# A change to a kernel

A Trainium2 kernel in Tile. Each change is traced through the code before it is run; then its result is given, and at the end why.

## The inputs

From the reference program:

~~~python
D_MODEL = 1024
BATCH = 1
SEQ = 256
DEPTH = 1
HEAD_DIM = 64
N_DIFF_HEADS = D_MODEL // 2 // (2 * HEAD_DIM)
DIFF_WIDTH = N_DIFF_HEADS * 2 * HEAD_DIM
N_DIL_HEADS = D_MODEL // 2 // HEAD_DIM
DIL_WIDTH = N_DIL_HEADS * HEAD_DIM
MIX_WIDTH = DIFF_WIDTH + DIL_WIDTH
DIL_PATTERNS = ((128, 1), (512, 4), (2048, 16))
N_BUCKETS = 32
REL_MAX_DIST = 1024
Q_BLOCK = 128
N_EXPERTS = 16
EC_K = 2
D_FF = 256 * ((8 * D_MODEL // 3 + 255) // 256)
NORM_EPS = 1e-6
SUBLN_EPS = 1e-5
NEG = -1e30
DEPTH_2 = 2
GRID_W = 64
CTX_LEN = 256
N_MIXERS = 3
ROPE_THETA = 10000.0
LN_EPS = 1e-5
RMS_EPS = 1e-6
D_FF_2 = 4 * D_MODEL
MLA_HEADS = 8
MLA_Q_RANK = 512
MLA_KV_RANK = 256
MLA_NOPE = 128
MLA_ROPE = 64
MLA_V = 128
NA_HEADS = 16
NA_HEAD_DIM = D_MODEL // NA_HEADS
NA_WIN_ROWS = 8
NA_WIN_COLS = 16
GQA_HEAD_DIM = 128
GQA_Q_HEADS = D_MODEL // GQA_HEAD_DIM
GQA_KV_HEADS = GQA_Q_HEADS // 4
GQA_GROUP = GQA_Q_HEADS // GQA_KV_HEADS
_drawn_inputs = setup_inputs
def setup_inputs(seed=0):
    out = dict(first_inputs(seed))
    for name, value in second_inputs(seed + 1).items():
        if name != "x":
            out[name + "_2"] = value
    return out
def setup_inputs(seed=0):
    import zlib
    import numpy as np
    out = dict(_drawn_inputs(seed))
    spreads = {}
    factors = {'lam_q1': 3.134,
     'lam_q2': 8.0,
     'subln_g': 4.225,
     'norm2_g': 3.586,
     'norm_f_g': 2.85,
     'mla_q_norm_2': 8.0,
     'mla_kv_norm_2': 8.0,
     'na_b_qkv_2': 8.0,
     'na_rpb_2': 8.0}
    for name, (base, spread) in spreads.items():
        noise = np.random.default_rng([zlib.crc32(name.encode()), seed]).standard_normal(out[name].shape)
        drawn = base * np.exp(spread * noise) if base else spread * noise
        out[name] = __import__('jax').numpy.asarray(drawn.astype(out[name].dtype))
    for name, factor in factors.items():
        out[name] = (out[name] * factor).astype(out[name].dtype)
    return out
~~~

## The kernel

This version passes the check below. Parts that the changes do not touch are left out, as marked.

~~~python
import math
from contextlib import ExitStack
import numpy as np
import concourse.bass as bass
import concourse.tile as tile
from concourse import mybir
F32 = mybir.dt.float32
F32R = mybir.dt.float32r
AF = mybir.ActivationFunctionType
OP = mybir.AluOpType
AX = mybir.AxisListType
PSUM = bass.MemoryType.PSUM
DRAM = bass.MemoryType.DRAM
S = 256
D = 1024
NE = 16
CAP = 32
# ... lines 18 to 21 left out
NEG = -1e30
COLS = {}
# ... lines 24 to 41 stand in the diff
    large = 8 + (np.log(nf / np.float32(8)) / np.float32(math.log(128.0)) * np.float32(8)).astype(np.int32)
    large = np.minimum(large, 15)
    return np.where(rel > 0, 16, 0) + np.where(n < 8, n, large)
def shape_constants():
    d = np.arange(-255, 256)
    hot = np.zeros((32, 511), np.float32)
    hot[_bucket(d), np.arange(511)] = 1.0
    mult = (np.abs(d) <= 64).astype(int) + (d % 4 == 0) + (d % 16 == 0)
    add = np.zeros((12, 511), np.float32)
    add[4:] = np.where(mult > 0, np.log(np.maximum(mult, 1)), NEG).astype(np.float32)
    t = np.zeros((128, NTABS), np.float32)
    def put(name, v):
        o, w = TABS[name]
        t[:, o:o + w] = np.asarray(v, np.float32).reshape(128, w)
# ... lines 56 to 59 left out
    put("slot", np.broadcast_to(np.tile(np.arange(1, 33), 16), (128, 512)))
    sel = np.zeros((128, 2))
# ... lines 62 to 67 left out
    tok = np.arange(256)
    cos = np.zeros((256, 64), np.float32)
    sin = np.zeros((256, 64), np.float32)
    for b, pos in enumerate((tok // 64, tok % 64)):
        ang = pos.astype(np.float32)[:, None] * freqs[None]
        for half in range(2):
# ... lines 74 to 81 left out
    put("namask", np.tile(np.where(ok, 0.0, NEG)[::-1], (2, 1)))
# ... lines 83 to 89 left out
        self.next = 0
        self.tiles = {}
# ... lines 92 to 94 left out
    def pump(self):
        while self.next < len(self.items):
            key, tag, fn = self.items[self.next]
            if self.free[tag] == 0:
                return
            self.free[tag] -= 1
            self.tiles[key] = fn()
            self.tags[key] = tag
            self.next += 1
# ... lines 104 to 111 left out
def pull(gen, n=1):
    for _ in range(n):
        next(gen, None)
def drain(gen):
    for _ in gen:
        pass
class Kernel:
# ... lines 119 to 123 left out
        self.flip = 0
# ... lines 125 to 132 left out
    def copy(self, out, in_):
        self.flip ^= 1
        if self.flip:
            self.nc.scalar.copy(out, in_)
        else:
            self.nc.vector.tensor_copy(out, in_)
    def bank(self, tag, shape, name):
        if tag == "gu":
            return self.psp.tile([128, 2, 512], F32, name=name, tag=tag, bufs=2)
        return self.psp.tile(shape, F32, name=name, tag=tag, bufs=2)
    def s8(self, shape, name, dt=F32):
        return self.s8p.tile(shape, dt, name=name, tag="s8")
    def col(self, name, k):
        o, w = COLS[name]
# ... lines 147 to 155 stand in the diff
        W = w.shape[-1]
        return bass.AP(tensor=w.tensor, offset=w.offset + r0 * W + c0,
                       ap=[[W, 128], [128 * W, nk], [1, ncol]])
    def debug(self, name, ap):
        if name in self.dbg:
            self.nc.sync.dma_start(self.dbg[name], ap)
    def rstd(self, out, ssq, scale, eps):
        self.nc.scalar.activation(out, ssq, AF.Sqrt, bias=self.eps[eps], scale=scale)
        self.nc.vector.reciprocal(out, out)
    def transpose_to(self, src, k0, n, tag, name, ident=None):
        p = self.bank(tag, [128, n, 256], name)
        for k in range(n):
            for tt in range(2):
                self.nc.tensor.transpose(p[:, k, tt * 128:tt * 128 + 128],
                                         src[:, tt, (k0 + k) * 128:(k0 + k + 1) * 128],
                                         self.ident if ident is None else ident)
        return p
    def run(self):
        tc, nc = self.tc, self.nc
        with ExitStack() as es:
            self.const = es.enter_context(tc.tile_pool(name="const", bufs=1))
            self.dram = es.enter_context(tc.tile_pool(name="scratch", bufs=1, space=DRAM))
            self.psp = es.enter_context(tc.tile_pool(name="ps", bufs=1, space=PSUM))
            self.s8p = es.enter_context(tc.tile_pool(name="s8", bufs=5, side="right", reuse_waits="tile"))
            self.cwp = es.enter_context(tc.tile_pool(name="cw", bufs=4, side="right", reuse_waits="tile"))
            es.enter_context(tc.manual_schedule())
            self.setup()
            self.weight_loads()
# ... lines 184 to 191 stand in the diff
        kw = {} if side is None else {"side": side}
        return es.enter_context(self.tc.tile_pool(name=name, bufs=1, reuse_waits="tile", **kw))
    def setup(self):
        nc, a, c = self.nc, self.a, self.const
# ... lines 196 to 203 stand in the diff
        self.eps = {}
        for e in (1e-6, 1e-5):
# ... lines 206 to 208 left out
        self.idxg = c.tile([128, NE, 2], F32, name="idxg")
        self.mod0 = c.tile([128, 48, 2], F32, name="mod0")
        self.mod1 = c.tile([128, 48, 2], F32, name="mod1")
        self.modrow = [self.dram.tile([2, 2, 1024], F32, name="modrow%d" % i) for i in range(2)]
# ... lines 213 to 218 left out
    def weight_loads(self):
# ... lines 220 to 243 left out
        def mlp(who, l, q):
            add((who, "w1", l, 0), (8, 256), self.kp(a["w1"][l], 0, 8, 0, 256), q)
            for c in range(16):
# ... lines 247 to 253 stand in the diff
        mla("c", nc.gpsimd)
# ... lines 255 to 265 left out
        self.live = 0
        self.slots = []
# ... lines 268 to 270 left out
        self.slots = list(pools)
        self.slot0 = self.nconv
    def convert(self):
        nc = self.nc
        key = self.split_order[self.nconv]
        t = self.lw.take(key)
        s = (self.nconv - self.slot0) % len(self.slots)
        self.nconv += 1
        self.live += 1
        n0, n1 = t.shape[1], t.shape[2]
        n = n0 * n1
        parts = []
        for nm in ("wh", "wl"):
            x = self.slots[s].tile([128, 2048], F32R, name=nm, tag=nm + str(s), bufs=1)
            parts.append(x[:, :n].rearrange("p (a b) -> p a b", a=n0))
        h = n0 // 2
        for s in (slice(0, h), slice(h, n0)):
            nc.scalar.copy(parts[0][:, s], t[:, s])
            nc.vector.tensor_tensor(parts[1][:, s], t[:, s], parts[0][:, s].bitcast(F32), op=OP.subtract)
        self.lw.done(key)
        self.conv[key] = parts
# ... lines 292 to 298 left out
        while key not in self.conv:
# ... lines 300 to 305 left out
    def ada_prepare(self):
        nc = self.nc
# ... lines 308 to 318 stand in the diff
                              ap=[[W, 128], [128 * W, 4], [1, 512]])
                def fn(src=src):
                    t = pool.tile([128, 4, 512], F32, name="adaw", tag="adaw", bufs=nbuf)
                    q.dma_start(t, src)
# ... lines 323 to 336 stand in the diff
                for g in range(4):
# ... lines 338 to 364 stand in the diff
        sh = mod[:, kinds[0] * 8:kinds[0] * 8 + 8, who]
        sc = mod[:, kinds[1] * 8:kinds[1] * 8 + 8, who]
        t = self.cm[name]
        def col(n):
            return self.cols[:, COLS[n][0]:COLS[n][0] + 8]
# ... lines 370 to 378 left out
    def front(self, es, right):
        tc, nc, a = self.tc, self.nc, self.a
        fw = es.enter_context(tc.tile_pool(name="fw", bufs=2))
# ... lines 382 to 408 stand in the diff
        self.set_slots([fwl, fwl])
# ... lines 410 to 450 stand in the diff
            w, f = self.weight(("f", "win", i), True)
            g, part = divmod(i // 2, 3)
            h = 2 * (i % 2)
            p = self.bank("c", [128, 2, 256], "prj")
            for j in range(2):
                for k in range(8):
                    ls, rs = [t[:, k, j * 128:j * 128 + 128] for t in (w if part == 1 else hT)], \
                             [t[:, k] for t in (hT if part == 1 else w)]
# ... lines 459 to 465 stand in the diff
                nc.vector.tensor_scalar(qk[g][:, h:h + 2], p, 0.125, None, op0=OP.mult)
            elif part == 1:
# ... lines 468 to 492 left out
        def diff_a(h, qt):
            e, r = scores(h, qt, (h, h))
            nc.vector.tensor_scalar(e[:, 0], e[:, 0], r[:, 0:1], None, op0=OP.mult)
# ... lines 496 to 510 stand in the diff
            nc.scalar.activation(jk, oo, AF.Square, accum_out=ossq[:, qt, h:h + 1])
        def dil_a(i, qt):
            e, r = scores(8 + i, qt, (4 + 2 * i, 5 + 2 * i))
# ... lines 514 to 526 stand in the diff
                    c0 = 512 + (2 * i + j) * 64
# ... lines 528 to 561 stand in the diff
            for h in range(4):
# ... lines 563 to 565 left out
        for k in (4, 6, 0, 2):
            p = self.transpose_to(o, k, 2, "d", "trp2")
            self.put(oT, (slice(None), slice(k, k + 2)), p, self.col("subln", 0) if k < 4 else None)
# ... lines 569 to 610 stand in the diff
        for _ in range(CAP // 8):
# ... lines 612 to 615 left out
        for tt in range(2):
# ... lines 617 to 621 left out
        p = self.bank("d", [128, 2, NE], "pfx")
        triu = self.tab("triu")
# ... lines 624 to 630 stand in the diff
        slot = self.tab("slot").rearrange("p (e r) -> p e r", e=NE)
# ... lines 632 to 658 stand in the diff
        le = Loader({"g": 4, "d": 0})
        self.le = le
# ... lines 661 to 681 left out
        for e in range(NE):
# ... lines 683 to 685 left out
            for i in range(5):
                for jj in range(2):
# ... lines 688 to 699 stand in the diff
                for t in xs:
                    nc.tensor.matmul(p, t[:, tt, k * 128:k * 128 + 128], oh[:, tt], start=n == 0, stop=n == 3)
                    n += 1
            if k % 2:
                nc.vector.tensor_scalar(xeT[:, k], p, self.col("norm2", k), None, op0=OP.mult)
            else:
                nc.scalar.activation(xeT[:, k], p, AF.Copy, scale=self.col("norm2", k))
        self.ed = self.pool(es, "ed")
        ew = self.pool(es, "ew")
        self.sw = self.rows = self.pool(es, "sw")
        le.free["d"] = 3
        le.pump()
        ctx = self.ctx_stream()
        steps = 112
# ... lines 714 to 720 stand in the diff
                        for j in range(4):
# ... lines 722 to 730 left out
            if e == NE - 1:
                drain(ctx)
# ... lines 733 to 739 left out
            hT = ew.tile([128, 6, 128], F32, name="hT")
# ... lines 741 to 753 left out
            nc.vector.tensor_scalar(sg, self.tab("iota"), self.idxg[:, e, 0:1], self.idxg[:, e, 1:2],
                                    op0=OP.is_equal, op1=OP.mult)
# ... lines 756 to 781 left out
    def put(self, op, sl, src, scale=None, bias=None):
        nc = self.nc
        if len(op) == 1:
            o = op[0][sl]
            if scale is None:
                self.copy(o, src)
            elif bias is None:
                nc.vector.tensor_scalar(o, src, scale, None, op0=OP.mult)
            else:
                nc.vector.tensor_scalar(o, src, scale, bias, op0=OP.mult, op1=OP.add)
            return
        hi, lo = op[0][sl], op[1][sl]
        if bias is not None:
            full = self.tw.tile([128, 256], F32, name="full", tag="full", bufs=2)
            nc.scalar.activation(full, src, AF.Identity, bias=bias, scale=scale)
            nc.vector.tensor_copy(hi, full)
            nc.vector.tensor_sub(lo, full, hi.bitcast(F32))
        elif scale is not None:
            nc.scalar.activation(hi, src, AF.Copy, scale=scale)
            nc.vector.scalar_tensor_tensor(lo, src, scale, hi.bitcast(F32), op0=OP.mult, op1=OP.subtract)
        else:
            nc.scalar.copy(hi, src)
            nc.vector.tensor_sub(lo, src, hi.bitcast(F32))
    def fm(self, n, split, tag, name):
        if split:
            return [self.tw.tile([128, n, 256], F32R, name=name + p, tag=tag + p, bufs=1) for p in "hl"]
# ... lines 808 to 822 left out
        cos = self.tab("cos")[:, tt * 64:tt * 64 + 64]
        sin = self.tab("sin")[:, tt * 64:tt * 64 + 64].rearrange("p (b h f) -> p b h f", b=2, h=2)
# ... lines 825 to 834 left out
        st = self.sw.tile([128, 2], F32, name="rnst", tag="rnst", bufs=4)
        nc.scalar.activation(dst, p, AF.Square, accum_out=st[:, 0:1])
# ... lines 837 to 845 left out
        for tt in range(2):
# ... lines 847 to 857 left out
        for tt in range(2):
# ... lines 859 to 875 left out
        for tt in range(2):
# ... lines 877 to 914 left out
        scale = 192.0 ** -0.5
# ... lines 916 to 995 left out
        pend = []
# ... lines 997 to 1015 left out
        st = self.rows.tile([128, 2, 2, 6], F32, name="bst", tag="bst", bufs=1)
        mv = self.rows.tile([128, 2, 2], F32, name="bmv", tag="bmv", bufs=1)
        r = self.rows.tile([128, 2], F32, name="brs", tag="brs", bufs=1)
        for tt in range(2):
# ... lines 1020 to 1111 left out
        for tt in range(2):
# ... lines 1113 to 1144 left out
                nc.vector.tensor_scalar(dst[:, 2 * i + j], p[:, j], self.col("bqkv", part * 8 + 2 * i + j), scale,
                                        op0=OP.add, op1=OP.mult)
# ... lines 1147 to 1150 left out
    def ctx_stream(self):
        nc, a = self.nc, self.a
        s8 = self.s8
# ... lines 1154 to 1157 left out
        hT = self.fm(8, False, None, "hcT")
# ... lines 1159 to 1166 left out
        py = {}
        def bank(tt, hf):
            def fn():
                if (tt, hf) not in py:
                    py[tt, hf] = self.bank("c", [128, 512], "pyc")
                return py[tt, hf]
            return fn
# ... lines 1174 to 1180 left out
        for tt in self.proj_out([("c", "mwo", i) for i in range(4)], oT, False,
                                [[bank(tt, hf) for hf in range(2)] for tt in range(2)]):
# ... lines 1183 to 1185 left out
        drain(rn)
        hT = self.fm(8, False, None, "hcT2")
# ... lines 1188 to 1191 left out
        acc = s8([128, 2, D], "accc")
        yield from self.mlp(1, 0, hT, False, acc)
        g2 = [self.row(self.modrow[0], (2 + 1) * 1024 + hf * 512, 512, 2) for hf in range(2)]
# ... lines 1195 to 1197 left out
        nc.gpsimd.dma_start(self.ctx2, x)
        yield
# ... lines 1200 to 1206 stand in the diff
                def fn(part=part, i=i):
                    t = self.fp.tile([128, 8, 256], F32, name="fraw", tag="adaw", bufs=2)
# ... lines 1209 to 1220 left out
        hT = [self.s8([128, 8, 256], "hcT3")]
# ... lines 1222 to 1231 left out
        rt = self.rtab
        W = 127
# ... lines 1234 to 1237 left out
        bias = {}
        def load_bias(i):
            t = bb[i % 3]
            for s in range(2):
                for j in range(2):
                    nc.gpsimd.dma_start(t[64 * s:64 * s + 64, j, 4:10],
                                        bass.AP(tensor=rt.tensor,
                                                offset=rt.offset + (2 * i + j) * 15 * W + (5 - s) * W,
                                                ap=[[1, 64], [W, 6], [1, 64]]))
            m = self.tab("namask")
            nc.gpsimd.tensor_add(t[:, :, 4:10], t[:, :, 4:10],
                                 m[:, None, None, :].to_broadcast([128, 2, 6, 64]))
            bias[i] = t
# ... lines 1251 to 1282 left out
                    nc.tensor.transpose(p[:, kt], e[:, j, kt * 128:kt * 128 + 128], self.tab("flip64"))
# ... lines 1284 to 1297 left out
        pend = []
# ... lines 1299 to 1309 left out
    def tail(self, es):
        tc, nc, a = self.tc, self.nc, self.a
        self.tw = self.rows = self.pool(es, "tw")
        self.slots[2] = self.tw
        e0 = es.enter_context(ExitStack())
        self.fp = self.pool(e0, "fp")
        fill = self.filler()
        next(fill)
        x = self.x
        st = self.tw.tile([128, 2, 2], F32, name="tst", tag="tst")
        with ExitStack() as e1:
            self.sw = self.pool(e1, "mlaw")
            for tt in range(2):
                jk = self.sw.tile([128, D], F32, name="tjk", tag="tjk", bufs=1)
# ... lines 1324 to 1330 stand in the diff
            self.debug("xf", x)
            kT, v = self.s8([128, 8, 256], "kTx"), self.s8([128, 2, D], "vx")
# ... lines 1333 to 1339 left out
            n = 0
# ... lines 1341 to 1347 stand in the diff
        acc = new_acc()
        drain(self.proj_out([("x", "mwo", i) for i in range(4)], oT, True, acc))
        def finish(acc, layer, which, name, gn, bn, npull, g):
            for _ in self.resid_norm(x, [[t[:, 0], t[:, 1]] for t in acc], layer, which, 0,
                                     lambda hf: g[:, hf * 512:hf * 512 + 512]):
                pull(fill, npull)
            if name is None:
                return None
            hT = self.fm(8, True, "f", "hTx")
# ... lines 1357 to 1363 stand in the diff
            self.vbias = self.sw.tile([128, D], F32, name="vbias")
            nc.gpsimd.dma_start(self.vbias, self.row_bcast(a["na_b_qkv"], 2048, D))
            acc = new_acc()
# ... lines 1367 to 1374 left out
            drain(fill)
            qT, kT, v = self.s8([128, 8, 256], "qTn"), self.s8([128, 8, 256], "kTnx"), self.s8([128, 2, D], "vnx")
            for part, dst, scale in ((0, qT, 0.125), (1, kT, 1.0), (2, v, 1.0)):
                for i in range(4):
                    drain(self.na_proj(lambda p, i: self.weight(("x", "qkv", p, i), True), part, i, hT, dst, scale,
# ... lines 1380 to 1382 left out
        with ExitStack() as e1:
            self.sw = self.pool(e1, "naw")
            drain(self.na_attention(qT, kT, v, oT))
        g = self.row(self.modrow[1], 0, 1024, 2)
        acc = new_acc()
        drain(self.proj_out([("x", "nwo", i) for i in range(4)], oT, True, acc))
        with ExitStack() as e1:
# ... lines 1390 to 1396 left out
            drain(self.mlp(0, 1, hT, True, acc))
# ... lines 1398 to 1406 left out
def arrays(inputs):
# ... lines 1408 to 1420 left out
    col = lambda v: v.reshape(-1, 128).T
    parts = {
        "norm1": i["norm1_g"][0], "norm2": i["norm2_g"][0], "normf": i["norm_f_g"], "subln": i["subln_g"][0],
# ... lines 1424 to 1430 stand in the diff
    out.update(shape_constants())
# ... lines 1432 to 1450 left out
~~~

## The check

Each version is built for the chip and then run in the instruction-level simulator with its race detector on. The run must end, and the outputs must be finite and agree with the reference within bounds. A version can fail by a data race, a semaphore race, a deadlock, NaN or inf, wrong values, a read of memory that it has not written, or a refusal by the build. The simulator fills memory that was never written with NaN and refuses most reads of bytes that still belong to an earlier tile. Tile gives a tile its slot at its first write; tiles of one tag take their slots in the order in which the code first writes them, while other ready work may be reordered; a deadlock over slots is found when the kernel is built.

## Change 1, to the kernel above

~~~diff
--- before.py
+++ after.py
@@ -24,18 +24,19 @@
 _n = 0
 for _name, _w in [("norm1", 8), ("norm2", 8), ("normf", 8), ("subln", 1), ("qn", 4), ("kvn", 2),
                   ("l1g0", 8), ("l1b0", 8), ("l2g0", 8), ("l2b0", 8), ("l1g1", 8), ("l1b1", 8),
-                  ("bqkv", 24), ("c", 8), ("cc", 8)]:
+                  ("bqkv", 24), ("c", 8), ("cc", 8), ("adab", 96)]:
     COLS[_name] = (_n, _w)
     _n += _w
 NCOLS = _n
 TABS = {}
 _n = 0
-for _name, _w in [("ident", 128), ("iota", 256), ("sel", 2), ("cos", 128), ("sin", 128), ("namask", 64),
-                  ("flip64", 128), ("tok", 2), ("flip", 128), ("triu", 128), ("slot", 512), ("rep", 128)]:
+for _name, _w in [("ident", 128), ("sel", 2), ("cos", 128), ("sin", 128), ("namask", 64),
+                  ("flip64", 128), ("iota", 256), ("rep", 128), ("tok", 2), ("flip", 128), ("triu", 128),
+                  ("slot", 512)]:
     TABS[_name] = (_n, _w)
     _n += _w
 NTABS = _n
-NKEPT = TABS["tok"][0]
+GROUPS = [0, TABS["iota"][0], TABS["tok"][0], NTABS]
 def _bucket(rel):
     n = np.abs(rel)
     nf = np.maximum(n, 1).astype(np.float32)
@@ -147,9 +148,12 @@
         return self.cols[:, o + k:o + k + 1]
     def tab(self, name):
         o, w = TABS[name]
-        if o >= NKEPT:
-            return self.tabs2[:, o - NKEPT:o - NKEPT + w]
-        return self.tabs[:, o:o + w]
+        g = max(i for i in range(3) if GROUPS[i] <= o)
+        return self.tabs[g][:, o - GROUPS[g]:o - GROUPS[g] + w]
+    def load_tabs(self, g, pool, q):
+        n0, n1 = GROUPS[g:g + 2]
+        self.tabs[g] = pool.tile([128, n1 - n0], F32, name="tabs%d" % g)
+        q.dma_start(self.tabs[g], self.a["c_tabs"][:, n0:n1])
     def row_bcast(self, src, off, n):
         return bass.AP(tensor=src.tensor, offset=src.offset + off, ap=[[0, 128], [1, n]])
     def kp(self, w, r0, nk, c0, ncol):
@@ -184,8 +188,8 @@
             right = es.enter_context(ExitStack())
             with ExitStack() as ex:
                 with ExitStack() as fr:
-                    xn, oh = self.front(fr, right)
-                self.experts(ex, right, xn, oh)
+                    xn, oh, slots = self.front(fr, right)
+                self.experts(ex, right, xn, oh, slots)
             with ExitStack() as tl:
                 self.tail(tl)
     def pool(self, es, name, side=None):
@@ -196,8 +200,8 @@
         self.x = c.tile([128, 2, D], F32, name="xacc")
         for tt in range(2):
             nc.sync.dma_start(self.x[:, tt], a["x"][tt * 128:tt * 128 + 128])
-        self.tabs = c.tile([128, NKEPT], F32, name="tabs")
-        nc.scalar.dma_start(self.tabs, a["c_tabs"][:, :NKEPT])
+        self.tabs = {}
+        self.load_tabs(0, c, nc.scalar)
         self.cols = c.tile([128, NCOLS], F32, name="cols")
         nc.scalar.dma_start(self.cols, a["cols"])
         self.ident = self.tab("ident")
@@ -247,7 +251,7 @@
                 if c < 15:
                     add((who, "w1", l, c + 1), (8, 256), self.kp(a["w1"][l], 0, 8, (c + 1) * 256, 256), q)
                 add((who, "w2", l, c), (2, 1024), self.kp(a["w2"][l], c * 256, 2, 0, 1024), q)
-        for i in range(12):
+        for i in (0, 2, 4, 1, 3, 5, 6, 8, 10, 7, 9, 11):
             add(("f", "win", i), (8, 256), self.kp(a["w_in"], 0, 8, i * 256, 256), nc.sync)
         for i in range(4):
             add(("f", "wout", i), (2, 1024), self.kp(a["w_out"], i * 256, 2, 0, 1024), nc.sync)
@@ -308,11 +312,11 @@
         for i, n in enumerate(("c", "cc")):
             o, w = COLS[n]
             nc.scalar.activation(self.sc32[:, :, i], self.cols[:, o:o + w], AF.Silu)
-    def ada(self, layer, pool, nbuf, loader, tag):
+    def ada(self, layer, pool, nbuf, loader, tag, q, q2):
         nc = self.nc
-        q = nc.gpsimd
         W = 6144
         w = self.a["ada_w"][layer]
+        b = self.a["ada_b"]
         for ch in range(12):
             for h in range(2):
                 src = bass.AP(tensor=w.tensor, offset=w.offset + h * 512 * W + ch * 512,
@@ -323,14 +327,27 @@
                     return t
                 loader.add(("a", ch, h), "a", fn)
         yield
-        b = self.a["ada_b"]
         mod = (self.mod0, self.mod1)[layer]
         sel = self.tab("sel")
+        o, _ = COLS["adab"]
+        bcol = self.cols[:, o + 48 * layer:o + 48 * layer + 48]
+        def collect(ch, m, bt):
+            kind, half = divmod(ch, 2)
+            if kind in (2, 5):
+                p = self.bank(tag, [128, 512], "adar")
+                nc.tensor.matmul(p[:2, :], sel, m, start=True, stop=True)
+                nc.vector.tensor_add(bt, p[:2, :], bt)
+                q2.dma_start(self.modrow[layer][:, kind // 3, half * 512:half * 512 + 512], bt)
+            else:
+                p = self.bank(tag, [128, 4, 2], "adac")
+                for i in range(4):
+                    nc.tensor.matmul(p[:, i, :], m[:, i * 128:i * 128 + 128], sel, start=True, stop=True)
+                for i in range(2):
+                    nc.vector.scalar_tensor_tensor(mod[:, ch * 4:ch * 4 + 4, i], p[:, :, i],
+                                                   1.0 if kind in (1, 4) else 0.0, bcol[:, ch * 4:ch * 4 + 4],
+                                                   op0=OP.add, op1=OP.add)
+        last = None
         for ch in range(12):
-            bt = pool.tile([128, 512], F32, name="adab", tag="adab", bufs=1)
-            nc.gpsimd.memset(bt, 0.0)
-            q.dma_start(bt[0:2, :], bass.AP(tensor=b.tensor, offset=b.offset + layer * W + ch * 512,
-                                            ap=[[0, 2], [1, 512]]))
             p = self.bank(tag, [128, 512], "adap")
             for h in range(2):
                 t = loader.take(("a", ch, h))
@@ -338,27 +355,19 @@
                     nc.tensor.matmul(p[32 * g:32 * g + 32, :], self.sc32[:, 4 * h + g, :], t[:, g],
                                      start=h == 0, stop=h == 1, skip_group_check=True)
                 loader.done(("a", ch, h))
-                if h == 0:
-                    yield
+            if last is not None:
+                collect(*last)
+            bt = None
+            if ch // 2 in (2, 5):
+                bt = pool.tile([2, 512], F32, name="adab", tag="adab", bufs=1)
+                q2.dma_start(bt, bass.AP(tensor=b.tensor, offset=b.offset + layer * W + ch * 512, ap=[[0, 2], [1, 512]]))
             m = pool.tile([128, 512], F32, name="adam", tag="adam", bufs=1)
-            nc.vector.tensor_add(m, p, bt)
-            kind, half = divmod(ch, 2)
-            if kind in (2, 5):
-                p = self.bank(tag, [128, 512], "adar")
-                nc.tensor.matmul(p[:2, :], sel, m, start=True, stop=True)
-                r = pool.tile([2, 512], F32, name="adarow", tag="adab", bufs=1)
-                nc.vector.tensor_copy(r, p[:2, :])
-                q.dma_start(self.modrow[layer][:, kind // 3, half * 512:half * 512 + 512], r)
-            else:
-                p = self.bank(tag, [128, 4, 2], "adac")
-                for i in range(4):
-                    nc.tensor.matmul(p[:, i, :], m[:, i * 128:i * 128 + 128], sel, start=True, stop=True)
-                o = mod[:, ch * 4:ch * 4 + 4, :]
-                if kind in (1, 4):
-                    nc.vector.tensor_scalar(o, p, 1.0, None, op0=OP.add)
-                else:
-                    nc.vector.tensor_copy(o, p)
-            yield
+            self.copy(m, p)
+            last = (ch, m, bt)
+            if ch < 11:
+                yield
+        collect(*last)
+        yield
     def modulation(self, name, layer, kinds, who, g=None, b=None):
         nc = self.nc
         mod = (self.mod0, self.mod1)[layer]
@@ -382,27 +391,21 @@
         q = nc.gpsimd
         tbd = self.dram.tile([12, 511], F32, name="tbd")
         f1 = self.pool(es, "f1")
-        self.tabs2 = f1.tile([128, NTABS - NKEPT], F32, name="tabs2")
         rb = f1.tile([32, 12], F32, name="rb")
         lv = f1.tile([128, 4, 64], F32, name="lv")
         wr = f1.tile([128, 8, NE], F32, name="wr")
         hot = f1.tile([32, 512], F32, name="hot")
         addt = f1.tile([12, 512], F32, name="addt")
-        q.dma_start(self.tabs2, a["c_tabs"][:, NKEPT:])
-        q.dma_start(hot[:, :511], a["c_hot"])
-        q.dma_start(rb, a["rel_bias"])
-        q.dma_start(addt[:, :511], a["c_add"])
+        nc.scalar.dma_start(hot[:, :511], a["c_hot"])
+        nc.scalar.dma_start(rb, a["rel_bias"])
+        nc.scalar.dma_start(addt[:, :511], a["c_add"])
+        self.load_tabs(2, f1, nc.sync)
         for i, n in enumerate(("lam_q1", "lam_k1", "lam_q2", "lam_k2")):
-            q.dma_start(lv[:, i, :], self.row_bcast(a[n], 0, 64))
-        q.dma_start(wr, a["w_router"].rearrange("(k p) e -> p k e", p=128))
-        rt = self.s8([16, 15, 127], "rt")
-        nc.gpsimd.memset(rt, 0.0)
-        q.dma_start(rt[:, :, 48:79], a["na_rpb"])
-        self.rtab = self.dram.tile([16, 15, 127], F32, name="rtab")
-        q.dma_start(self.rtab, rt)
+            nc.sync.dma_start(lv[:, i, :], self.row_bcast(a[n], 0, 64))
+        nc.sync.dma_start(wr, a["w_router"].rearrange("(k p) e -> p k e", p=128))
         fa = self.pool(es, "fa")
-        la = Loader({"a": 3})
-        ag = self.ada(0, fa, 3, la, "c")
+        la = Loader({"a": 4})
+        ag = self.ada(0, fa, 4, la, "c", nc.sync, nc.scalar)
         next(ag)
         f2 = ExitStack()
         fwl = self.pool(f2, "fwl")
@@ -410,41 +413,41 @@
         x = self.x
         xn = self.s8([128, 2, D], "xn")
         st = f1.tile([128, 2, 2], F32, name="st")
-        def norm(xn):
-            for tt in range(2):
-                nc.scalar.activation(xn[:, tt], x[:, tt], AF.Square, accum_out=st[:, tt, 0:1])
-            for tt in range(2):
-                self.rstd(st[:, tt, 1:2], st[:, tt, 0:1], 1.0 / D, 1e-6)
-                nc.vector.tensor_scalar(xn[:, tt], x[:, tt], st[:, tt, 1:2], None, op0=OP.mult)
-        norm(xn)
+        warm = f1.tile([128, 2], F32, name="warm")
+        nc.scalar.activation(warm[:, 0:1], self.eps[1e-5], AF.Sqrt)
+        nc.scalar.activation(xn[:, 0], x[:, 0], AF.Square, accum_out=st[:, 0, 0:1])
+        nc.vector.tensor_tensor_reduce(xn[:, 1], x[:, 1], x[:, 1], 1.0, 0.0, op0=OP.mult, op1=OP.add,
+                                       accum_out=st[:, 1, 0:1])
+        for tt in range(2):
+            self.rstd(st[:, tt, 1:2], st[:, tt, 0:1], 1.0 / D, 1e-6)
+        nc.scalar.activation(xn[:, 0], x[:, 0], AF.Copy, scale=st[:, 0, 1:2])
+        nc.vector.tensor_scalar(xn[:, 1], x[:, 1], st[:, 1, 1:2], None, op0=OP.mult)
         hT = [fwl.tile([128, 8, 256], F32R, name="hT" + n) for n in "hl"]
         for k in range(0, 8, 2):
             p = self.transpose_to(xn, k, 2, "d", "trp")
             for j in range(2):
                 self.put(hT, (slice(None), k + j), p[:, j], self.col("norm1", k + j))
+            if k == 2:
+                self.convert()
         p = self.bank("c", [128, 512], "tpb")
         nc.tensor.matmul(p[:12, :511], rb, hot[:, :511], start=True, stop=True)
         nc.vector.tensor_add(addt[:, :511], p[:12, :511], addt[:, :511])
         q.dma_start(tbd, addt[:, :511])
         bias = {}
         def load_bias(h, q):
-            t = fw.tile([128, 2, 256], F32, name="tbias", tag="tbias", bufs=6)
+            t = fw.tile([128, 2, 256], F32, name="tbias", tag="tbias", bufs=NB)
             q.dma_start(t, bass.AP(tensor=tbd.tensor, offset=tbd.offset + h * 511, ap=[[1, 128], [128, 2], [1, 256]]))
             bias[h] = t
-        for h in range(6):
+        NB = 4
+        for h in range(NB):
             load_bias(h, q)
-        self.ada_prepare()
-        la.pump()
-        le = f1.tile([128, 2], F32, name="le")
-        lj = f1.tile([128, 64], F32, name="lj")
-        for i in range(2):
-            nc.vector.tensor_tensor_reduce(lj, lv[:, 2 * i], lv[:, 2 * i + 1], 1.0, 0.0, op0=OP.mult,
-                                           op1=OP.add, accum_out=le[:, i:i + 1])
-        nc.scalar.activation(le, le, AF.Exp)
-        nlam = f1.tile([128, 1], F32, name="nlam")
-        lam_init = 0.8 - 0.6 * math.exp(0.0)
-        nc.vector.tensor_sub(nlam, le[:, 1:2], le[:, 0:1])
-        nc.vector.tensor_scalar(nlam, nlam, -lam_init, None, op0=OP.add)
+        rt = self.s8([16, 15, 127], "rt")
+        nc.gpsimd.memset(rt, 0.0)
+        q.dma_start(rt[:, :, 48:79], a["na_rpb"])
+        self.rtab = self.dram.tile([16, 15, 127], F32, name="rtab")
+        q.dma_start(self.rtab, rt)
+        n2, _ = COLS["norm2"]
+        nc.gpsimd.tensor_mul(wr, wr, self.cols[:, n2:n2 + 8, None].to_broadcast([128, 8, NE]))
         qk = [self.s8([128, 8, 256], "qk%d" % i) for i in range(2)]
         v = self.s8([128, 2, D], "v")
         def proj(i):
@@ -459,7 +462,7 @@
                     self.mm(p[:, j], ls, rs, k == 0, k == 7)
             f()
             if part == 0:
-                qt = fw.tile([128, 2, 256], F32, name="qtm", tag="qtm", bufs=2)
+                qt = fw.tile([128, 2, 256], F32, name="qtm", tag="qtm", bufs=1)
                 nc.scalar.copy(qt, p)
                 yield
                 p = self.transpose_to(qt, 0, 2, "d", "qtr", self.tab("flip"))
@@ -496,15 +499,18 @@
             nc.vector.tensor_scalar(e[:, 1], e[:, 1], r[:, 1:2], nlam, op0=OP.mult, op1=OP.mult)
             nc.gpsimd.tensor_add(e[:, 0], e[:, 0], e[:, 1])
             return e
-        def diff_b(h, qt, e):
-            p = self.bank("d", [128, 2, 128], "dt")
-            for kt in range(2):
-                nc.tensor.transpose(p[:, kt], e[:, 0, kt * 128:kt * 128 + 128], self.tab("flip"))
-            pt = fw.tile([128, 2, 128], F32, name="pt", tag="pt")
-            self.copy(pt, p)
+        def turn(e, n, name):
+            p = self.bank("d", [128, 2, 2, 128], name)
+            for j in range(n):
+                for kt in range(2):
+                    nc.tensor.transpose(p[:, j, kt], e[:, j, kt * 128:kt * 128 + 128], self.tab("flip"))
+            pt = fw.tile([128, 2, 2, 128], F32, name="pt", tag="pt")
+            self.copy(pt[:, :n], p[:, :n])
+            return pt
+        def diff_b(h, qt, pt):
             po = self.bank("d", [128, 128], "dpv")
             for kt in range(2):
-                nc.tensor.matmul(po, pt[:, kt], v[:, kt, h * 128:h * 128 + 128], start=kt == 0, stop=kt == 1)
+                nc.tensor.matmul(po, pt[:, 0, kt], v[:, kt, h * 128:h * 128 + 128], start=kt == 0, stop=kt == 1)
             oo = o[:, qt, h * 128:h * 128 + 128]
             nc.vector.tensor_copy(oo, po)
             jk = fw.tile([128, 128], F32, name="jk", tag="jk")
@@ -514,13 +520,7 @@
             for j in range(2):
                 nc.vector.tensor_scalar(e[:, j], e[:, j], r[:, j:j + 1], None, op0=OP.mult)
             return e
-        def dil_b(i, qt, e):
-            p = self.bank("d", [128, 2, 2, 128], "dt2")
-            for j in range(2):
-                for kt in range(2):
-                    nc.tensor.transpose(p[:, j, kt], e[:, j, kt * 128:kt * 128 + 128], self.tab("flip"))
-            pt = fw.tile([128, 2, 2, 128], F32, name="pt2", tag="pt2")
-            self.copy(pt, p)
+        def dil_b(i, qt, pt):
             po = self.bank("d", [128, 2, 64], "dpv2")
             for j in range(2):
                 for kt in range(2):
@@ -528,34 +528,48 @@
                     nc.tensor.matmul(po[:, j], pt[:, j, kt], v[:, kt, c0:c0 + 64], start=kt == 0, stop=kt == 1)
             c0 = 512 + 2 * i * 64
             self.copy(o[:, qt, c0:c0 + 128], po.rearrange("p a b -> p (a b)"))
-        def projs(r):
-            for i in r:
-                yield from proj(i)
-        drain(projs(range(6)))
-        fill = projs(range(6, 12))
+        g = proj(0)
+        next(g)
+        la.pump()
+        self.ada_prepare()
+        g2 = proj(2)
+        next(g2)
+        drain(g)
+        le = f1.tile([128, 2], F32, name="le")
+        lj = f1.tile([128, 64], F32, name="lj")
+        for i in range(2):
+            nc.vector.tensor_tensor_reduce(lj, lv[:, 2 * i], lv[:, 2 * i + 1], 1.0, 0.0, op0=OP.mult,
+                                           op1=OP.add, accum_out=le[:, i:i + 1])
+        nc.scalar.activation(le, le, AF.Exp)
+        nlam = f1.tile([128, 1], F32, name="nlam")
+        lam_init = 0.8 - 0.6 * math.exp(0.0)
+        nc.vector.tensor_sub(nlam, le[:, 1:2], le[:, 0:1])
+        nc.vector.tensor_scalar(nlam, nlam, -lam_init, None, op0=OP.add)
+        drain(g2)
+        drain(proj(4))
+        fill = {0: 1, 1: 3, 2: 5, 4: 6, 5: 8, 6: 10, 8: 7, 9: 9, 10: 11}
         units = [("diff", h, qt) for h in range(4) for qt in range(2)]
         units += [("dil", i, qt) for i in range(4) for qt in range(2)]
         pend = []
-        def finish():
-            kind, i, qt, st = pend.pop(0)
-            (diff_b if kind == "diff" else dil_b)(i, qt, st)
-            if qt == 1:
-                for h in ((i,) if kind == "diff" else (4 + 2 * i, 5 + 2 * i)):
-                    if h + 6 < 12:
-                        load_bias(h + 6, nc.sync)
-        for n, (kind, i, qt) in enumerate(units):
-            pend.append((kind, i, qt, (diff_a if kind == "diff" else dil_a)(i, qt)))
-            if n < 7:
-                pull(fill)
-            elif n == 7:
-                drain(fill)
-            else:
+        for n in range(len(units) + 2):
+            if n < len(units):
+                kind, i, qt = units[n]
+                pend.append((kind, i, qt, (diff_a if kind == "diff" else dil_a)(i, qt)))
+            done = pend.pop(0) if n >= 2 else None
+            if done:
+                kind, i, qt, e = done
+                pt = turn(e, 1 if kind == "diff" else 2, "dt")
+            g = proj(fill[n]) if n in fill else iter(())
+            next(g, None)
+            if n % 2:
                 pull(ag)
-            if len(pend) > 2:
-                finish()
-        while pend:
-            finish()
-            pull(ag)
+            if done:
+                (diff_b if kind == "diff" else dil_b)(i, qt, pt)
+                if qt == 1:
+                    for h in ((i,) if kind == "diff" else (4 + 2 * i, 5 + 2 * i)):
+                        if h + NB < 12:
+                            load_bias(h + NB, nc.scalar)
+            drain(g)
         or_ = f1.tile([128, 2, 4], F32, name="or_")
         self.rstd(or_, ossq, 1.0 / 128, 1e-5)
         for qt in range(2):
@@ -569,42 +583,47 @@
         py = [self.bank("gu", [128, 2, 512], "pyf") for tt in range(2)]
         for i, _ in enumerate(self.proj_out([("f", "wout", i) for i in range(4)], oT, True, py)):
             pass
-        for tt in range(2):
-            nc.vector.tensor_add(x[:, tt], x[:, tt], py[tt].rearrange("p a b -> p (a b)"))
-        self.debug("x1", x)
         f2.close()
-        self.expert_loads(right)
         xn = self.s8([128, 2, D], "xn2")
-        norm(xn)
-        pull(ag, 3)
-        h2T = self.s8([128, 8, 256], "h2T")
-        for k in range(0, 8, 2):
-            p = self.transpose_to(xn, k, 2, "d", "trp3")
-            for j in range(2):
-                self.put([h2T], (slice(None), k + j), p[:, j], self.col("norm2", k + j))
-        xs = [self.s8([128, 2, D], "xn2" + n, F32R) for n in "hl"]
-        nc.scalar.copy(xs[0], xn)
-        nc.gpsimd.tensor_tensor(xs[1], xn, xs[0].bitcast(F32), op=OP.subtract)
-        p = self.bank("d", [128, 2, NE], "rl")
-        for tt in range(2):
-            for k in range(8):
-                nc.tensor.matmul(p[:, tt], h2T[:, k, tt * 128:tt * 128 + 128], wr[:, k], start=k == 0, stop=k == 7)
-        pull(ag, 2)
+        x1T = self.s8([128, 8, 256], "x1T")
+        p = self.bank("c", [128, 2, NE], "rl")
         nm = f1.tile([128, 2], F32, name="rnm")
-        nc.vector.tensor_reduce(nm, p, axis=AX.X, op=OP.max)
-        nc.vector.tensor_scalar(nm, nm, -1.0, None, op0=OP.mult)
         aff = f1.tile([128, 2, NE], F32, name="aff")
         rs = f1.tile([128, 2], F32, name="rs")
         for tt in range(2):
-            nc.scalar.activation(aff[:, tt], p[:, tt], AF.Exp, bias=nm[:, tt:tt + 1], accum_out=rs[:, tt:tt + 1])
+            nc.vector.tensor_add(x[:, tt], x[:, tt], py[tt].rearrange("p a b -> p (a b)"))
+            nc.scalar.activation(xn[:, tt], x[:, tt], AF.Square, accum_out=st[:, tt, 0:1])
+            for k in range(0, 8, 4):
+                pt = self.bank("d", [128, 4, 128], "trp3")
+                for j in range(4):
+                    nc.tensor.transpose(pt[:, j], x[:, tt, (k + j) * 128:(k + j + 1) * 128], self.ident)
+                self.copy(x1T[:, k:k + 4, tt * 128:tt * 128 + 128], pt)
+        self.rstd(st[:, :, 1], st[:, :, 0], 1.0 / D, 1e-6)
+        nc.scalar.activation(warm[:, 1:2], st[:, 0, 1:2], AF.Exp)
+        for tt in range(2):
+            for k in range(8):
+                nc.tensor.matmul(p[:, tt], x1T[:, k, tt * 128:tt * 128 + 128], wr[:, k], start=k == 0, stop=k == 7)
+        self.debug("x1", x)
+        nc.vector.tensor_reduce(nm, p, axis=AX.X, op=OP.max)
+        nc.vector.scalar_tensor_tensor(nm, nm, -1.0, st[:, :, 1], op0=OP.mult, op1=OP.mult)
+        for tt in range(2):
+            nc.scalar.activation(aff[:, tt], p[:, tt], AF.Exp, bias=nm[:, tt:tt + 1], scale=st[:, tt, 1:2],
+                                 accum_out=rs[:, tt:tt + 1])
         nc.vector.reciprocal(rs, rs)
         for tt in range(2):
             nc.vector.tensor_scalar(aff[:, tt], aff[:, tt], rs[:, tt:tt + 1], None, op0=OP.mult)
+        pull(ag)
+        self.expert_loads(right)
+        xs = [self.s8([128, 2, D], "xn2" + n, F32R) for n in "hl"]
+        for tt in range(2):
+            nc.scalar.activation(xn[:, tt], x[:, tt], AF.Copy, scale=st[:, tt, 1:2])
+            nc.scalar.copy(xs[0][:, tt], xn[:, tt])
+            nc.gpsimd.tensor_tensor(xs[1][:, tt], xn[:, tt], xs[0][:, tt].bitcast(F32), op=OP.subtract)
         self.debug("aff", aff)
         p = self.bank("d", [128, 256], "affT")
         for tt in range(2):
             nc.tensor.transpose(p[:NE, tt * 128:tt * 128 + 128], aff[:, tt], self.ident)
-        pull(ag, 4)
+        pull(ag)
         wk = f1.tile([NE, 256], F32, name="wk")
         nc.vector.tensor_copy(wk, p[:NE])
         m8 = f1.tile([NE, 8], F32, name="m8")
@@ -624,7 +643,6 @@
         nc.tensor.matmul(p[:, 0], triu, mk[:, 0], start=True, stop=True)
         nc.tensor.matmul(p[:, 1], triu, mk[:, 1], start=True, stop=False)
         nc.tensor.matmul(p[:, 1], ones, mk[:, 0], start=False, stop=True)
-        pull(ag, 2)
         sl = f1.tile([128, 2, NE], F32, name="sl")
         nc.vector.tensor_mul(sl, mk, p)
         oh = self.s8([128, 2, NE, CAP], "oh", F32R)
@@ -632,27 +650,28 @@
         for tt in range(2):
             nc.vector.tensor_tensor(oh[:, tt], slot, sl[:, tt, :, None].to_broadcast([128, NE, CAP]),
                                     op=OP.is_equal)
-        ta = f1.tile([128, 2, NE, 2], F32, name="ta")
+        ta = self.const.tile([128, 2, NE, 2], F32, name="ta")
         tok = self.tab("tok")
         for tt in range(2):
             nc.gpsimd.tensor_copy(ta[:, tt, :, 0], tok[:, tt:tt + 1].to_broadcast([128, NE]))
             nc.gpsimd.tensor_copy(ta[:, tt, :, 1], aff[:, tt])
-        p = self.bank("d", [CAP, NE, 2], "idg")
-        ohf = oh.bitcast(F32)
-        for e in range(NE):
-            for tt in range(2):
-                nc.tensor.matmul(p[:, e], ohf[:, tt, e], ta[:, tt, e], start=tt == 0, stop=tt == 1)
-        ig = f1.tile([CAP, NE, 2], F32, name="ig")
-        nc.vector.tensor_copy(ig, p)
-        p = self.bank("d", [128, NE, 2], "idg4")
-        nc.tensor.matmul(p, self.tab("rep")[:CAP, :], ig, start=True, stop=True)
-        nc.vector.tensor_copy(self.idxg, p)
         drain(ag)
         self.modulation("c0a", 0, (0, 1), 1)
         self.modulation("x0a", 0, (0, 1), 0, "normf")
         self.modulation("c0m", 0, (3, 4), 1, "l1g0", "l1b0")
         self.modulation("x0m", 0, (3, 4), 0, "l1g0", "l1b0")
-        return xs, oh
+        def slots():
+            p = self.bank("d", [CAP, NE, 2], "idg")
+            ohf = oh.bitcast(F32)
+            for e in range(NE):
+                for tt in range(2):
+                    nc.tensor.matmul(p[:, e], ohf[:, tt, e], ta[:, tt, e], start=tt == 0, stop=tt == 1)
+            ig = self.const.tile([CAP, NE, 2], F32, name="ig")
+            nc.vector.tensor_copy(ig, p)
+            p = self.bank("d", [128, NE, 2], "idg4")
+            nc.tensor.matmul(p, self.tab("rep")[:CAP, :], ig, start=True, stop=True)
+            nc.vector.tensor_copy(self.idxg, p)
+        return xs, oh, slots
     def expert_loads(self, right):
         nc, a = self.nc, self.a
         self.eg = self.pool(right, "eg", "right")
@@ -688,12 +707,13 @@
                     le.add(("d", e, i, jj), "d", down(e, i, jj))
             le.add(("d", e, 5, 0), "d", down(e, 5, 0))
         le.pump()
-    def experts(self, es, right, xs, oh):
+    def experts(self, es, right, xs, oh, slots):
         tc, nc, a = self.tc, self.nc, self.a
         le = self.le
         xp = self.pool(es, "xe")
+        self.load_tabs(1, xp, nc.gpsimd)
         xeT = xp.tile([128, 8, NE * CAP], F32, name="xeT")
-        for k in range(8):
+        def gather(k):
             p = self.bank("d", [128, 512], "gat")
             n = 0
             for tt in range(2):
@@ -714,7 +734,13 @@
         got = 0
         for e in range(NE):
             ps = {n: self.bank("gu", [128, 2, 512], "eg" + n[2:3]) for n in ("w_gate", "w_up")}
+            if e == 0:
+                gather(0)
             for k in range(8):
+                if e == 0 and k < 7:
+                    gather(k + 1)
+                elif e == 0:
+                    slots()
                 for n in ("w_gate", "w_up"):
                     w = le.take((n, e, k))
                     for h in range(2):
@@ -1200,7 +1226,7 @@
     def filler(self):
         nc, a = self.nc, self.a
         lf = Loader({"a": 2})
-        ag = self.ada(1, self.fp, 2, lf, "c")
+        ag = self.ada(1, self.fp, 2, lf, "c", nc.gpsimd, nc.gpsimd)
         next(ag)
         for part in (1, 2):
             for i in range(4):
@@ -1324,7 +1350,7 @@
                 nc.scalar.activation(jk, x[:, tt], AF.Square, accum_out=st[:, tt, 0:1])
                 self.rstd(st[:, tt, 1:2], st[:, tt, 0:1], 1.0 / D, 1e-6)
                 nc.vector.tensor_scalar(x[:, tt], x[:, tt], st[:, tt, 1:2], None, op0=OP.mult)
-            pull(fill, 4)
+            pull(fill, 2)
             hT = self.fm(8, True, "f", "hT")
             drain(self.modulate(hT, x, "x0a", "d"))
             self.affine(x, "norm_f_g", None, 0, 1024, 2)
@@ -1341,7 +1367,7 @@
             for _ in self.mla(0, hT, kT, v, kp, True, ql, mk, lambda n: eb[:, n % 2]):
                 n += 1
                 if n in (4, 6, 7, 11, 12):
-                    pull(fill, 2)
+                    pull(fill, 1)
         g = self.row(self.modrow[0], 0, 1024, 2)
         def new_acc():
             return [self.bank("gu", [128, 2, 512], "accx") for tt in range(2)]
@@ -1357,7 +1383,7 @@
             drain(self.modulate(hT, x, name, "d"))
             self.affine(x, gn, bn, layer, 1024, 2)
             return hT
-        hT = finish(acc, 0, 0, "x0m", "ln1_g", "ln1_b", 4, g)
+        hT = finish(acc, 0, 0, "x0m", "ln1_g", "ln1_b", 2, g)
         self.debug("xa0", x)
         with ExitStack() as e1:
             self.sw = self.pool(e1, "mlpw")
@@ -1424,7 +1450,7 @@
         "qn": i["mla_q_norm_2"][0], "kvn": i["mla_kv_norm_2"][0],
         "l1g0": i["ln1_g_2"][0], "l1b0": i["ln1_b_2"][0], "l2g0": i["ln2_g_2"][0], "l2b0": i["ln2_b_2"][0],
         "l1g1": i["ln1_g_2"][1], "l1b1": i["ln1_b_2"][1], "bqkv": i["na_b_qkv_2"][0],
-        "c": i["c_2"][0], "cc": i["c_ctx_2"],
+        "c": i["c_2"][0], "cc": i["c_ctx_2"], "adab": i["ada_b_2"],
     }
     out["cols"] = np.concatenate([col(parts[n]) for n in COLS], 1)
     out = {k: np.ascontiguousarray(v) for k, v in out.items()}
~~~

### Trace

1. The hunks in order.
   - COLS gains "adab" (96). TABS is reordered, and GROUPS cuts it into three.
   - `tab`/`load_tabs` index a dict of tiles. `run` passes on a third result, `slots`.
   - `setup` loads group 0. The order of the win loads changes.
   - `ada` takes queues `q`, `q2`, adds its bias after the `sel` matmul, and defers `collect` by one chunk (tags adam, adab, adaw; PSUM tag "c").
   - `front`: loads change queue, `la` goes to 4 slots, the norm is split over two engines, `convert` runs early, tbias has 4 buffers, `rt` is later, `wr` is pre-scaled.
   - Attention: `turn` is split from diff_b/dil_b, and projections run in the order of `fill`.
   - Router: it works on raw x, transposed, with rstd inside Exp. `ta` and `ig` move to const.
   - `experts`: `gather` and `slots` run inside expert 0.
   - `filler` and `tail`: new pull counts. `arrays`: adab.

2. Tables. Group 0 is ident 128, sel 2, cos 128, sin 128, namask 64, flip64 128, so 578 columns; iota starts at 578, rep at 834, tok at 962, and NTABS is 1732. `g = max(i for i in range(3) if GROUPS[i] <= o)` gives 0, 1, 2 correctly at 0, 578 and 962. Is any group read before its load? Group 2 (tok, flip, triu, slot) is loaded at the top of `front`, and its printed readers all lie in `front`. Group 1 (iota, rep) is loaded at the top of `experts`; iota is read in the `sg` line and rep in `slots`, both called there. f1 has gone by then, but neither table lives in it.

3. Bias columns. `i["ada_b_2"]` holds 2 x 6144 values, so `reshape(-1, 128).T` is [128, 96], with layer 1 at column 48. Chunk ch covers elements 512ch onward, columns 4ch to 4ch+3. The adac matmul puts element i*128+p on partition p, column i, matching `bcol[:, ch*4:ch*4+4]`. Formerly bt sat in rows 0 and 1 only and `sel` carried it through; adding it after `sel` has the same value. `scalar_tensor_tensor` has one PSUM input and an SBUF input, which the Trainium skill's PSUM page permits (two PSUM inputs would read zeros).

4. `ada` slots. At ch=0 there is no `last`; m is written and yielded. At ch=1 adap takes one "c" bank, `collect(0)` takes the second, reads m(0), then m(1) is written into the only adam slot. At ch=5, `collect(4)` adds p into bt(4) and starts its DMA before bt(5) is first written, so adab with one buffer only waits backwards. At ch=11 both `collect(10)` and, after the loop, `collect(11)` run. No cycle within `ada`.

5. Does anything else hold a "c" bank across `pull(ag)`? Pulls fall on odd n; `fill` at n=1, 5, 9 is 3, 8, 9, each with part 1. The part 0 branch copies p out before its yield. The part 1 branch is left out, as is `scores`. A prj bank read only after the yield would starve collect; the printed lines do not show that. "rl" is written after the loop and read by Exp before the next `pull(ag)`.

6. Pull count: 12 resumptions after the first `next(ag)`. n=1,3,...,17 gives 9, then two single pulls, then `drain(ag)` before `modulation`. All chunks are collected. `sc32` is written by `ada_prepare` before n=1, and `la.pump` comes earlier too.

7. Projection order. The take order is 0, 2, 4, then 1, 3, 5, 6, 8, 10, 7, 9, 11, equal to the new add order. `split_order` is set in unseen lines; whether it follows the add order cannot be read. The early `convert` at k==2 takes entry 0. Data: diff h=2 starts at n=4 and needs 1 (n=0) and 3 (n=1); its v from 5 (n=2) is needed at n=6. dil 0 at n=8 needs 6 (n=4) and 8 (n=5), v from 10 (n=6). dil 2 at n=12 needs 7 (n=8), 9 (n=9), with 11 at n=10. Each precedes its use, since `drain(g)` ends each n.

8. qtm with one buffer: proj(0) is drained before proj(1) starts at n=0. proj(2) runs between, but part 1 allocates no qtm.

9. tbias with 4 slots. h=0..3 are loaded first. The unit finished at n=3 loads 4, n=5 loads 5, n=7 loads 6, n=9 loads 7; dil 0 (n=8) needs 4, 5 and dil 1 (n=10) needs 6, 7. n=11 loads 8 and 9 for n=12; n=13 loads 10 and 11 for n=14. A reused slot's readers were emitted earlier: diff_a of h=0 ended at n=1. Good.

10. `turn`: for diff only j=0 is transposed, copied by `pt[:, :n]` and read by `pt[:, 0, kt]`, so no unwritten half is read. A [128,2,2,128] tile is 2 KiB, one bank. `pend` holds three e tiles at most, as before, and n=16, 17 only pop.

11. Router. `wr` is multiplied by the norm2 columns on GpSimd, all SBUF. Logits are rstd times x·(g w); rstd is positive, so max(p)·(-rstd) is the right bias, and `scale=st[:, tt, 1:2]` supplies the factor. The two `p[:, tt]` groups share a bank but run one after the other, so the second start's clearing of bits does not hurt a finished sum. Rounding order differs slightly; a flipped selection needs near ties at fp32 level. `warm` is written and its sources exist.

12. s8 slots: five. Front order of the calls is xn, rt, qk0, qk1, v, o; later xn2, x1T, the two xs, oh. That is five, as with h2T before. xs and oh now stay live into expert 0: gather(7) is emitted at k=6 and slots at k=7. Could ctx_stream, needing a third s8 tile, be pulled first? 112 steps over 16 experts is about 7 per expert, and two slots (xn2, x1T) are free early. The pull lines are left out, so a stall there is possible but not shown.

13. Experts data. gather(0) precedes k=0, gather(k+1) precedes the matmuls of k, so xeT[:, k] is always written first. `slots` writes idxg at k=7, ahead of the printed `sg` line. `ta` and `ig` are in const, so their bytes outlast f1.

14. Space. fw falls by 4 KiB (tbias), 2 KiB (qtm), 2 KiB (pt); adaw rises 8 KiB; f1 and const fall slightly. In experts xe gains 1.5 KiB against a slightly smaller const. The totals cannot be formed.

15. Filler: 24 yields became 12 and the printed pulls were halved; `drain(fill)` still ends it before na.

16. Weighing: no printed line fails. The riskiest new access is the late read of oh and xs beside ctx_stream; `gather(k + 1)` finishing at k=6 bounds it. Left over are unseen lines (`split_order`, part 1, ctx pulls), any of which could show as a slot deadlock. The forecast is a pass.

Verdict before the run: it passes the check (chance of passing: 73 in 100).

### Result

The version passed the check.

## Why change 1 passed

A near version deadlocked:

~~~text
DeadlockException: Deadlock detected!
Tile adac_1821 (needed by I-1822, InstMatmult from kernel.py::344) is waiting for a slot of tag 'c' of pool 'ps' (bufs=2); all of that tag's slots are held by adap_1808, rl_1758.
Tile adaw_1853 (needed by I-1854, InstDMACopy from kernel.py::326) is waiting for a slot of tag 'adaw' (without tag= or offset=, a tile's tag is its name) of pool 'fa' (bufs=3); all of that tag's slots are held by adaw_1564, adaw_1813, adaw_1819.
If the tiles on a line above must be live at the same time, raise bufs= for their tag or give some of them another tag.
  line 1458, in kernel: program(nc, ins)
  line 1449, in program: with tile.TileContext(nc) as tc:
~~~

From that version to this one (the hunks that bear on the fault; 20 others are left out):

~~~diff
--- before.py
+++ after.py
@@ -590,8 +600,8 @@
                 self.copy(x1T[:, k:k + 4, tt * 128:tt * 128 + 128], pt)
         self.rstd(st[:, :, 1], st[:, :, 0], 1.0 / D, 1e-6)
+        nc.scalar.activation(warm[:, 1:2], st[:, 0, 1:2], AF.Exp)
         for tt in range(2):
             for k in range(8):
                 nc.tensor.matmul(p[:, tt], x1T[:, k, tt * 128:tt * 128 + 128], wr[:, k], start=k == 0, stop=k == 7)
-        pull(ag)
         self.debug("x1", x)
         nc.vector.tensor_reduce(nm, p, axis=AX.X, op=OP.max)
@@ -603,4 +613,6 @@
         for tt in range(2):
             nc.vector.tensor_scalar(aff[:, tt], aff[:, tt], rs[:, tt:tt + 1], None, op0=OP.mult)
+        pull(ag)
+        self.expert_loads(right)
         xs = [self.s8([128, 2, D], "xn2" + n, F32R) for n in "hl"]
         for tt in range(2):
~~~

The tightest place is PSUM tag `c`, with `bufs=2`. One resumption of `ada` after the first chunk needs both slots: it allocates `adap`, then `collect(*last)` allocates `adac` (or `adar`) before `self.copy(m, p)` has read `adap`. So no other `c` tile may still await a reader when `pull(ag)` runs. Change 1 puts the router logits there: `p = self.bank("c", [128, 2, NE], "rl")`.

The near version called `pull(ag)` between the `rl` matmuls and `tensor_reduce(nm, p, ...)`. Its message shows the outcome: `adac_1821` waits while `adap_1808` and `rl_1758` hold both slots. The `rl` readers come later in the code, and `adap` is read only after `collect`. The `adaw_1853` line is likely a consequence, since those slots free only as `ada` proceeds.

In this version that call is gone. The first `pull(ag)` after the logits follows both Exp activations, the last readers of `rl`, so a slot can be released first. The rule, a slot stays held until its tile's last reader, decides here because `tc.manual_schedule()` makes each engine issue its instructions in the code's order. The build found the deadlock, so nothing reached a chip.

The trace in hindsight. Steps 4 and 5 decided it: step 4 counted two `c` banks per `ada` resumption, and step 5 found `rl` "read by Exp before the next `pull(ag)`". Step 16 ranked the late read of `oh` and `xs` as riskiest, while the near run broke at `rl`. Step 16 slips once: `gather(k + 1)` ending at k=6 bounds the reads of `xs` only, since `slots()` still reads `oh` at k=7, as step 12 says. The recounts agree: 1732 table columns, 9 + 2 pulls with the twelfth resumption left to `drain(ag)`, and the tbias loads at n=3 to 13. Left-out lines bore on steps 5 (`scores`, the part 1 branch), 7 (`split_order`), 12 (the ctx pulls) and 14 (space totals); the pass settles these doubts for the build and simulator.

To carry over. Under `manual_schedule`, as here, when a generator that takes every slot of a PSUM tag is resumed at a new place, or a tile is moved onto that tag, check that each other tile of the tag has had its last access in code order before the resumption.
